# A change to a kernel

A Trainium2 kernel in raw Bass. Each change is traced through the code before it is run; then its result is given, and at the end why.

## The inputs

From the reference program:

~~~python
D_MODEL = 1024
BATCH = 1
SEQ = 512
DEPTH = 2
PLE_DIM = 256
EPS = 1e-6
A_GROUPS = 8
A_WIDTH = D_MODEL
CONV_WIDTH = 3
B_GROUPS = 8
B_WIDTH = D_MODEL
B_GDIM = B_WIDTH // B_GROUPS
B_CHUNK = 128
EVEN_IN = 4 * A_WIDTH + 3 * B_WIDTH
EVEN_MIX = A_WIDTH + B_WIDTH
EVEN_SPLITS = [A_WIDTH, 2 * A_WIDTH, 3 * A_WIDTH, 4 * A_WIDTH,
               4 * A_WIDTH + B_WIDTH, 4 * A_WIDTH + 2 * B_WIDTH]
C_HEADS = 8
C_DQK = D_MODEL // C_HEADS
C_DV = 2 * D_MODEL // C_HEADS
C_QK = C_HEADS * C_DQK
C_WIDTH = C_HEADS * C_DV
C_CHUNK = 128
ODD_IN = 2 * C_QK + 3 * C_WIDTH + 2 * C_HEADS
ODD_SPLITS = [C_QK, 2 * C_QK, 2 * C_QK + C_WIDTH, 2 * C_QK + 2 * C_WIDTH, 2 * C_QK + 3 * C_WIDTH]
N_EVEN = (DEPTH + 1) // 2
N_ODD = DEPTH // 2
kernel_name = 'hybrid_conv_gmlp_mlstm_trunk'
_drawn_inputs = setup_inputs
def setup_inputs(seed: int = 0) -> dict:
    key = jax.random.key(seed)
    ks = jax.random.split(key, 20)
    def nrm(k, shape, scale):
        return scale * jax.random.normal(k, shape, jnp.float32)
    f_bias = jnp.linspace(3.0, 6.0, C_HEADS, dtype=jnp.float32)
    b_if = jnp.concatenate([nrm(ks[16], (N_ODD, C_HEADS), 0.1),
                            f_bias[None, :] + nrm(ks[17], (N_ODD, C_HEADS), 0.1)], axis=-1)
    return {
        'x': nrm(ks[0], (BATCH, SEQ, D_MODEL), 1.0),
        'p': nrm(ks[1], (DEPTH, BATCH, SEQ, PLE_DIM), 1.0),
        'pre_g': 1.0 + nrm(ks[2], (DEPTH, D_MODEL), 0.02),
        'post_g': 1.0 + nrm(ks[3], (DEPTH, D_MODEL), 0.02),
        'ple_g': 1.0 + nrm(ks[4], (DEPTH, D_MODEL), 0.02),
        'w_ple': nrm(ks[5], (DEPTH, PLE_DIM, D_MODEL), PLE_DIM ** -0.5),
        'w_ple_gate': nrm(ks[6], (DEPTH, D_MODEL, D_MODEL), D_MODEL ** -0.5),
        'even_w_in': nrm(ks[7], (N_EVEN, D_MODEL, EVEN_IN), D_MODEL ** -0.5),
        'even_conv_w': nrm(ks[8], (N_EVEN, CONV_WIDTH, A_WIDTH), CONV_WIDTH ** -0.5),
        'even_ln_g': 1.0 + nrm(ks[9], (N_EVEN, B_WIDTH), 0.02),
        'even_ln_b': nrm(ks[10], (N_EVEN, B_WIDTH), 0.02),
        'even_w_s': nrm(ks[11], (N_EVEN, B_GROUPS, B_CHUNK, B_CHUNK), B_CHUNK ** -0.5),
        'even_b_s': nrm(ks[12], (N_EVEN, B_CHUNK, B_GROUPS), 0.1),
        'even_w_out': nrm(ks[13], (N_EVEN, EVEN_MIX, D_MODEL), EVEN_MIX ** -0.5),
        'odd_w_in': nrm(ks[14], (N_ODD, D_MODEL, ODD_IN), D_MODEL ** -0.5),
        'odd_b_if': b_if,
        'odd_mh_g': 1.0 + nrm(ks[15], (N_ODD, C_HEADS, C_DV), 0.02),
        'odd_w_out': nrm(ks[18], (N_ODD, C_WIDTH, D_MODEL), C_WIDTH ** -0.5),
    }
def setup_inputs(seed=0):
    import zlib
    import numpy as np
    out = dict(_drawn_inputs(seed))
    spreads = {}
    factors = {'ple_g': 28.867, 'even_ln_g': 15.351, 'even_ln_b': 15.567, 'odd_mh_g': 26.342}
    for name, (base, spread) in spreads.items():
        noise = np.random.default_rng([zlib.crc32(name.encode()), seed]).standard_normal(out[name].shape)
        drawn = base * np.exp(spread * noise) if base else spread * noise
        out[name] = __import__('jax').numpy.asarray(drawn.astype(out[name].dtype))
    for name, factor in factors.items():
        out[name] = (out[name] * factor).astype(out[name].dtype)
    return out
~~~

## The kernel

This version passes the check below. Parts that the changes do not touch are left out, as marked.

~~~python
import concourse.bass as bass
from concourse import mybir
F32 = mybir.dt.float32
F32R = mybir.dt.float32r
ACT = mybir.ActivationFunctionType
ALU = mybir.AluOpType
P = 128
SEQ = 512
D = 1024
TILES = SEQ // P
KD = D // P
PLE = 256
# ... lines 13 to 19 left out
FIRST = (0, 7)
LEAD = FIRST[1]
LAST = (6, 14)
ORDER_FIRST = (1, 2, 5, 6, 3, 7, 4)
ORDER = (1, 5, 6, 3, 2, 7, 4)
L_PLACE = {p: k for k, p in enumerate(ORDER)}
L_PLACE[21] = L_PLACE[3]
# ... lines 27 to 30 left out
def order(u):
    return PLAIN if u == 0 else ORDER_FIRST if u == LEAD else ORDER
# ... lines 33 to 41 left out
STEPS = [(u, p) for u in range(LEAD) for p in order(u)]
# ... lines 43 to 45 left out
STEPS += [(u, p) for u in range(LEAD, UNITS) for p in order(u)]
STEP = {what: g for g, what in enumerate(STEPS)}
def step_of(u, k):
    return 4 + 7 * (u - 1) + k + (TURN - OUT_STEP if u >= LEAD else 0)
# ... lines 50 to 59 left out
def x_buffer(u):
    return BX if u % 2 else BV if u < LEAD else BA
def a_buffer(u):
    return BA if u <= LEAD else BV
def source(u, p):
# ... lines 65 to 68 left out
    if p == 7 and u == LEAD:
# ... lines 70 to 73 left out
def s6_count(u):
    return 2 * (u - (u >= LEAD))
# ... lines 76 to 93 left out
def slot_ends():
# ... lines 95 to 99 left out
    def full(n):
        ends.append((PRODUCT, n))
    def tail(l):
        for nb in range(2 * l):
            for _ in range(3):
                half()
            full(N_OUT[l] + 4 * nb + 4)
        full(N_PLE[l] + 8)
        for nb in range(2):
            half()
            full(N_GATE[l] + 4 * nb + 4)
# ... lines 111 to 117 left out
A_GATE = [8, 24]
V_OUT = [0, 8]
def trunk(nc, x, p_in, slots, gif_w, g_rows, ln_rows, w_mix, b_mix, conv_w, gate_bias, head_g, out):
    base = (nc.sbuf_base + 63) // 64 * 64
    KB = 1024
    def region(at, *spec):
        made = []
        for name, shape, dtype in spec:
# ... lines 126 to 128 left out
            made.append(nc.alloc_sbuf_tensor_at(name, shape, dtype, offset=at))
            at += (size + 31) // 32 * 32
        assert at <= nc.sbuf_usable_end, at
# ... lines 132 to 134 left out
    L_AT = R_AT + 40 * KB
    H_AT = L_AT + 64 * KB
    SCALED_AT = H_AT + 16 * KB
    SQUARE_AT = SCALED_AT + 8 * KB
    Y_AT = SQUARE_AT + 4 * KB
    SMALL_AT = Y_AT + 32 * KB
    (ident, sums, rstds, conv_sb, head_g_sb, bias_sb, minus_half, eps_tile, b_tok, bn_out, bn_mv,
     sc, mask, den, rcp, rcp2, msq, fac, ssn, sel, num) = region(
        SMALL_AT, ("ident", [P, P], F32), ("sums", [P, 64], F32), ("rstds", [P, 64], F32),
# ... lines 144 to 150 left out
    scaled, square = region(SCALED_AT, ("scaled", [P, 2, D], F32), ("square", [P, D], F32))
# ... lines 152 to 154 left out
    l_hi, l_lo = region(L_AT, ("l_hi", [P, 7, 4, 2 * P], F32R), ("l_lo", [P, 7, 4, 2 * P], F32R))
    y32, = region(Y_AT, ("y32", [P, 16, SEQ], F32))
    v_even, = region(Y_AT + 16 * KB, ("v_even", [P, 8, TILES, P], F32))
    lefts = [region(Y_AT, ("f11", [P, 4, 2 * P], F32), ("f21", [P, 4, 2 * P], F32),
# ... lines 159 to 185 left out
    ple = [region(L_AT + at * KB, (f"ple{t}", [P, D], F32))[0] for t, at in enumerate((12, 20, 40, 48))]
# ... lines 187 to 211 left out
    bank = [nc.alloc_psum_tensor(f"bank{b}", [P, SEQ], F32) for b in range(8)]
# ... lines 213 to 223 left out
    act_freed = sem("act_freed")
# ... lines 225 to 298 left out
    first_xt = sem("first_xt")
    lhs_hi = {p: sem(f"lhs_hi{p}") for p in (1, 2, 4, 5, 6, 3, 7, 21)}
    lhs_lo = {p: sem(f"lhs_lo{p}") for p in (1, 2, 4, 5, 6, 3, 7, 21)}
    full_ready = {p: sem(f"full{p}_ready") for p in (11, 21, 12, 5, 7, 6, 3)}
# ... lines 303 to 366 left out
    def out_raw(h, p):
        x, y = y32[:, 8 * h:8 * h + 4], y32[:, 8 * h + 4:8 * h + 8]
        first, second = slice(0, 2 * P), slice(2 * P, SEQ)
# ... lines 370 to 378 left out
    def _(sp):
        def load(s, wait=True):
# ... lines 381 to 388 left out
        sp.dma_start(scaled[0:1, 1], g_rows[0:1, :]).then_inc(g_in, 16)
        sp.dma_start(h[:, 0], x[0:P, :]).then_inc(x_in[0], 16)
        sp.dma_start(h[:, 1], x[P:2 * P, :]).then_inc(x_in[1], 16)
        for half in range(2):
            c = slice(half * SLOT // 2, (half + 1) * SLOT // 2)
# ... lines 394 to 410 left out
        def fill(ph):
# ... lines 412 to 416 left out
            for u in range(max(FIRST[ph], 1), LAST[ph] + 1):
                more = u < LAST[ph]
                lead = u == LEAD
# ... lines 420 to 521 left out
        for half in range(2):
            c = slice(half * SEQ, (half + 1) * SEQ)
# ... lines 524 to 526 left out
        for half in range(2):
            c = slice(SEQ + half * 2 * P, SEQ + (half + 1) * 2 * P)
# ... lines 529 to 532 left out
    def _(pool):
# ... lines 534 to 538 left out
        link(pool.memset(ident[:, :], 0.0))
        pool.affine_select(out=ident[:, :], in_=ident[:, :], compare_op=ALU.not_equal, fill=1.0, base=0,
# ... lines 541 to 559 left out
        def late_sums(u):
            pool.wait_ge(w7_lo_ready, split_done(u, 6))
            add_in(u, B21, x_buffer(u), added_in[4])
            if u != LEAD:
# ... lines 564 to 613 left out
        pool.wait_ge(a_in, 16 * LEAD)
        add_in(LEAD, B11, BA, added_in[5])
        pool.wait_ge(w7_lo_ready, split_done(LEAD, 1))
        add_in(LEAD, B12, BX, s6_added)
# ... lines 618 to 620 left out
        add_in(LEAD, B22, BX, s6_added)
# ... lines 622 to 631 left out
        add_in(LEAD, B22, BV, added_in[7])
# ... lines 633 to 649 left out
    def _(act):
        def hi(s):
# ... lines 652 to 654 left out
            for half in range(2):
                c = slice(half * SLOT // 2, (half + 1) * SLOT // 2)
                act.activation(w7_hi[:, slot_ring(s), c], raw[:, r, c], ACT.Copy).then_inc(hi_ready, 1)
# ... lines 658 to 660 left out
        def square_any(src, dst, done, n=SEQ):
# ... lines 662 to 667 left out
        def x_high(e, t):
            for q in range(2):
                act.wait_ge(xt_ready, 2 * e + q + 1)
                act.activation(x_hi[:, 4 * q:4 * q + 4, t * P:(t + 1) * P],
                               bank[norm_bank(e // 4, t) + q][:, :].rearrange("p (k c) -> p k c", k=4),
                               ACT.Copy).then_inc(xhi_ready, 1)
        def hi7(g):
# ... lines 675 to 690 left out
            else:
# ... lines 692 to 703 left out
                if p == 6 and u == LEAD:
                    act.wait_ge(s6_added, 32)
            wait_ring_free(act, g)
            for half in range(2):
                c = slice(half * SLOT // 2, (half + 1) * SLOT // 2)
                if p == 6 and u != LEAD and u < OUT:
                    act.wait_ge(s6_sum, s6_count(u) + half - 1)
                act.activation(w7_hi[:, ring(g), c], raw7[:, source(u, p), c], ACT.Copy).then_inc(w7_hi_ready, 1)
        def first_high(half):
            c = slice(half * SLOT // 2, (half + 1) * SLOT // 2)
            act.wait_ge(w_first[half], 16)
            act.activation(w7_hi[:, ring(0), c], raw7[:, BX, c], ACT.Copy).then_inc(w7_hi_ready, 1)
        def x_squares(t):
            act.wait_ge(x_in[t], 16)
            c = 24 + 2 * t
            square_any(h[:, t], sums[:, c:c + 1], first_sum, D)
        def four(q):
            return q[:, :].rearrange("p (k c) -> p k c", k=4)
        def left(ph, t, q, p, full):
            b = bank[left_bank(ph, t) + q]
            at = slice((t % 2) * P, (t % 2 + 1) * P)
            act.wait_ge(first_xt, 8 * ph + 2 * t + q + 1)
            if p:
                act.activation(l_hi[:, L_PLACE[p], :, at], four(b), ACT.Copy).then_inc(lhs_hi[p], 1)
            if full:
                dst = lefts[ph][{11: 0, 21: 1, 12: 2}[full]]
                act.activation(dst[:, :, at], four(b), ACT.Copy).then_inc(full_ready[full], 1)
        def left_sum(ph, p):
            src = lefts[ph][{5: 3, 6: 0, 3: 2, 7: 1}[p]]
            act.wait_ge(full_ready[p], 2 * ph + 2 if p == 5 else ph + 1)
# ... lines 734 to 739 stand in the diff
                p = ((1, 2) if t < 2 else (21, 4))[q]
                act.wait_ge(first_xt, 2 * t + q + 1)
                act.activation(l_hi[:, L_PLACE[p], :, at], four(bank[left_bank(0, t) + q]),
                               ACT.Copy).then_inc(lhs_hi[p], 1)
        def first_full(t):
            at = slice((t % 2) * P, (t % 2 + 1) * P)
            for q, (p, full, dst) in enumerate(((1, 11, 0), (2, 12, 2)) if t < 2 else ((21, 21, 1),)):
                act.wait_ge(lhs_lo[p], t % 2 + 1)
                act.activation(lefts[0][dst][:, :, at], four(bank[left_bank(0, t) + q]),
                               ACT.Copy).then_inc(full_ready[full], 1)
        x_squares(0)
        x_squares(1)
        first_high(0)
        first_left(0, (0,))
        first_high(1)
        first_left(0, (1,))
        first_left(1)
        x_squares(2)
        hi7(1)
        first_full(0)
        x_squares(3)
        first_full(1)
        first_left(2)
        first_full(2)
        first_left(3)
# ... lines 765 to 771 stand in the diff
            act.wait_ge(prod_done, 2 * STEP[u, 5] + tp + 1)
            if u == FIRST[1]:
                act.wait_ge(full_ready[3], 2)
                act.wait_ge(lhs_lo[6], 2)
            elif u and KIND[u - 1] in "vq":
                act.wait_ge(s5_made, 2 * (u - 1) + tp + 1)
            elif u:
                act.wait_ge(s5_free, s5_used(u - 1, tp))
            act.activation(s5[:, tp], c_of(tp)[:, :], ACT.Copy).then_inc(s5_copied, 1)
        def v_copy0(half, tile):
            if tile == 3:
                act.wait_ge(prod_done, 2 * STEP[0, 22 if half else 21] + 2)
# ... lines 784 to 786 left out
            act.activation(v_even[:, 4 * half:4 * half + 4, tile, :], four(bank[4 * half + tile]),
                           ACT.Copy).then_inc(done, 1)
        def ac_copy(u, p, src, tp):
# ... lines 790 to 794 left out
            act.activation(ac_s[:, tp], src(tp)[:, 0:2 * P], ACT.Copy).then_inc(ac_ready, 1)
# ... lines 796 to 811 left out
        def conv_copy(n):
# ... lines 813 to 817 left out
            act.activation(y32[:, n], bank[6][:, :], ACT.Copy, scale=conv_sb[:, 2, n:n + 1]).then_inc(tap_ready, 1)
            act.activation(conv_in[:, n % 2, 2:], bank[6][:, :], ACT.Copy).then_inc(conv_ready, 1)
        def mixed(g):
            act.wait_ge(ybt_ready, g + 1)
            act.activation(y32[:, 8 + g], mixt_bank(g)[:, :], ACT.Copy, scale=0.5).then_inc(y32_b, 1)
        def out_high(h, p):
# ... lines 824 to 835 left out
            act.activation(l_hi[:, place], out_raw(h, p), ACT.Copy).then_inc(yhi_ready, 1)
        def y_high(tile):
# ... lines 838 to 842 left out
            act.activation(y0_tiles(tile, 1)[0], y32[:, tile:tile + 1], ACT.Copy).then_inc(yhi_ready, 1)
        hi7(2)
        for p in (5, 6, 7):
            left_sum(0, p)
# ... lines 847 to 852 left out
        left_sum(0, 3)
# ... lines 854 to 892 left out
        def p_high(l):
            for q in range(2):
# ... lines 895 to 897 left out
                act.activation(p_hi[l][:, q, :], p_sb[l][:, q, :], ACT.Copy).then_inc(phi_ready, 1)
# ... lines 899 to 902 left out
        def ple_copy(l, nb, t):
            act.wait_ge(product_ready, N_PLE[l] + PLE_ORDER[l].index((nb, t)) + 1)
            act.activation(ple[t][:, nb * SEQ:(nb + 1) * SEQ], bank[t][:, :], ACT.Copy).then_inc(act_freed, 1)
        def out_b_copy(tp):
            act.wait_ge(prod_done, 2 * STEP[OUT + 1, 1] + tp + 1)
            act.wait_ge(b_free, 2 * LAST[0] + tp + 1)
            act.activation(b_of(tp)[:, :], a_of(tp)[:, :], ACT.Copy).then_inc(out_b_copied, 1)
        def out_s5_copy(tp):
            act.wait_ge(prod_done, 2 * STEP[OUT + 1, 5] + tp + 1)
            act.wait_ge(s5_free, s5_used(LAST[0], tp))
            act.activation(s5[:, tp], c_of(tp)[:, :], ACT.Copy).then_inc(out_s5_copied, 1)
# ... lines 914 to 1019 left out
        def tail(l):
# ... lines 1021 to 1025 left out
            def tanh(nb, t):
# ... lines 1027 to 1030 left out
                act.activation(tanh_g[:, k % 2], bank[4 * nb + t][:, :], ACT.Tanh,
                               scale=0.5).then_inc(act_freed, 1)
            def last_tanh(half):
                c = slice(half * 2 * P, (half + 1) * 2 * P)
                act.wait_ge(product_ready, N_GATE[1] + 8 + half)
                act.wait_ge(gated_ready, 8 + 4 + 2)
                act.activation(tanh_g[:, 1, c], bank[LAST_GATE[half]][:, 0:2 * P], ACT.Tanh, scale=0.5).then_inc(act_freed, 1)
            def next_norm(t, half):
                if l == 0:
                    act.wait_ge(gated_ready, 4 * half + t + 1)
                    h_square(4 + t, t, half)
            hi(s + 2)
            hi(s + 3)
            for t in range(TILES):
                tanh(0, t)
            for t in range(TILES):
                next_norm(t, 0)
            if l == 0:
                hi7(TURN)
            tanh(1, 0)
            if l == 0:
                hi7(TURN + 1)
            tanh(1, 1)
# ... lines 1054 to 1069 stand in the diff
                hi7(TURN + 2)
                left(1, 2, 0, None, 21)
# ... lines 1072 to 1077 stand in the diff
            act.wait_ge(prod_done, 2 * STEP[7 + 2 * j, 3] + tp + 1)
            if j:
                act.wait_ge(num_ready, 8 * j - 4 + tp + 1)
            else:
                act.wait_ge(h_out, 16 * TILES)
            act.activation(v_odd[:, tp, :, 0:DV], c_of(tp)[:, :].rearrange("p (a c) -> p a c", a=2),
                           ACT.Copy).then_inc(c_free, 1)
        def q_copy(j, t):
            u, tp = 7 + 2 * j, t % 2
            act.wait_ge(prod_done, 2 * STEP[u, 2 if t < 2 else 4] + tp + 1)
            if j and t < 2:
                act.wait_ge(qkt_ready, 4 * j)
            if j and t == 1:
# ... lines 1091 to 1095 left out
            act.activation(q_tok(j, t), src[:, :], ACT.Copy).then_inc(freed, 1)
        def qk_copy(j, t):
            act.wait_ge(qkt_ready, 4 * j + t + 1)
            act.activation(qk[:, :, t * P:(t + 1) * P], four(bank[6 + t % 2]), ACT.Copy).then_inc(qk_ready, 1)
        def weights(j, n):
# ... lines 1101 to 1106 left out
            for a in range(2):
                act.activation(kw[:, n, a], q_tok(j, n)[:, (2 * a + 1) * P:(2 * a + 2) * P], ACT.Copy,
# ... lines 1109 to 1115 left out
        def num_copy(x, n, b):
# ... lines 1117 to 1119 left out
            act.activation(num[:, x % 2, n, :], bank[b][:, 0:DV + 1], ACT.Copy).then_inc(num_copied, 1)
# ... lines 1121 to 1141 left out
        def y_copy(x, f, b):
            act.wait_ge(yt_ready, 2 * x + f + 1)
            act.activation(y32[:, 2 * x + f], bank[b][:, :], ACT.Copy,
# ... lines 1145 to 1154 left out
        def scales():
            act.wait_ge(rowst_ready, 1)
            for kind, func in ((SC_C, ACT.Copy), (SC_E, ACT.Exp), (SC_W, ACT.Exp)):
                act.activation(sc[:, kind].rearrange("p n h -> p (n h)"), bank[7][:, 32 * kind:32 * kind + 32],
                               func).then_inc(sc_ready, 1)
            act.activation(sc[:, SC_D, 0:2].rearrange("p n h -> p (n h)"), bank[7][:, 96:112], ACT.Copy)\
               .then_inc(sc_ready, 1)
        def odd_tail(q):
            if q == 0:
                for tp in range(2):
                    z_tanh(3, 2 + tp)
                    o_tanh(3, 2 + tp)
                num_copy(6, 2, 6)
                num_copy(6, 3, 7)
                scale_rows(7, 4)
                exponents(7)
            if q == 1:
                for n, b in enumerate(LAST_NUM):
                    num_copy(7, n, b)
            if q == 2:
                for a in range(2):
                    for f in range(2):
# ... lines 1177 to 1183 stand in the diff
        left_sum(1, 7)
        for t in range(2):
            q_copy(0, t)
        hi7(TURN + 4)
        for tp in range(2):
            s5_copy(7, tp)
        hi7(TURN + 5)
        hi7(TURN + 6)
        for tp in range(2):
            v_copy(0, tp)
        hi7(TURN + 7)
        log_decay()
# ... lines 1196 to 1286 left out
    def _(dve):
        def lo(s):
            r, _ = raw_of(s)
            wait_slot_free(dve, s)
            for half in range(2):
                c = slice(half * SLOT // 2, (half + 1) * SLOT // 2)
                dve.wait_ge(hi_ready, 2 * s + half + 1)
                dve.tensor_tensor(w7_lo[:, slot_ring(s), c], raw[:, r, c], w7_hi[:, slot_ring(s), c].bitcast(F32),
                                  ALU.subtract).then_inc(lo_ready, 1)
# ... lines 1296 to 1300 left out
        def normalise(e, t, g):
# ... lines 1302 to 1306 left out
            dve.scalar_tensor_tensor(scaled[:, t % 2], h[:, t], rstds[:, e:e + 1], g[:, :], ALU.mult,
                                     ALU.mult).then_inc(scaled_ready, 1)
        def x_low(e, t):
            for q in range(2):
                dve.wait_ge(xhi_ready, 2 * e + q + 1)
                at = (slice(None), slice(4 * q, 4 * q + 4), slice(t * P, (t + 1) * P))
                dve.tensor_tensor(x_lo[at], bank[norm_bank(e // 4, t) + q][:, :].rearrange("p (k c) -> p k c", k=4),
                                  x_hi[at].bitcast(F32), ALU.subtract).then_inc(xlo_ready, 1)
        def lo7(g, halves=range(2)):
            wait_ring_free(dve, g)
            for half in halves:
                c = slice(half * SLOT // 2, (half + 1) * SLOT // 2)
                dve.wait_ge(w7_hi_ready, 2 * g + half + 1)
                dve.tensor_tensor(w7_lo[:, ring(g), c], raw7[:, source(*STEPS[g]), c],
                                  w7_hi[:, ring(g), c].bitcast(F32), ALU.subtract).then_inc(w7_lo_ready, 1)
        def add(u, p, dst, one, two, done):
            for half in range(2):
                c = slice(half * SLOT // 2, (half + 1) * SLOT // 2)
# ... lines 1325 to 1327 left out
            dve.wait_ge(y_raw_in, 16 * (u + 1))
            dve.wait_ge(w7_lo_ready, split_done(u, 1))
            add(u, 6, x_buffer(u), a_buffer(u), BY, s6_sum)
        def first_norm(t):
            dve.wait_ge(first_rstd, t + 1)
            if t >= 2:
                dve.wait_ge(first_xt, 2 * t - 2)
            dve.scalar_tensor_tensor(scaled[:, t % 2], h[:, t], rstds[:, 12 + t:13 + t], g_first[:, :], ALU.mult,
                                     ALU.mult).then_inc(first_scaled, 1)
        def four(q):
            return q[:, :].rearrange("p (k c) -> p k c", k=4)
        def left(ph, t, q, p):
# ... lines 1340 to 1346 stand in the diff
        def less(ph, t):
            _, f21, _, f5 = lefts[ph]
            b = bank[left_bank(ph, t) + 1]
            at = slice((t % 2) * P, (t % 2 + 1) * P)
            dve.wait_ge(full_ready[21], 2 * ph + t % 2 + 1)
            dve.wait_ge(first_xt, 8 * ph + 2 * t + 2)
            dve.tensor_tensor(f5[:, :, at], f21[:, :, at], four(b), ALU.subtract).then_inc(full_ready[5], 1)
        def left_sum(ph, p):
            src = lefts[ph][{5: 3, 6: 0, 3: 2, 7: 1}[p]]
            dve.wait_ge(lhs_hi[p], ph + 1)
            if p == 3 and ph == 0:
# ... lines 1358 to 1363 stand in the diff
            dve.wait_ge(full_ready[5], 2 * ph + 2)
            dve.tensor_tensor(f21[:, :, :], f11[:, :, :], f21[:, :, :], ALU.subtract).then_inc(full_ready[7], 1)
        def left_6(ph):
            f11, _, _, f5 = lefts[ph]
            dve.wait_ge(full_ready[7], ph + 1)
            dve.tensor_tensor(f11[:, :, :], f5[:, :, :], f11[:, :, :], ALU.subtract).then_inc(full_ready[6], 1)
            dve.wait_ge(full_ready[6], ph + 1)
        def left_3(ph):
            f11, _, f12, _ = lefts[ph]
            dve.wait_ge(full_ready[12], 2 * ph + 2)
            dve.tensor_tensor(f12[:, :, :], f11[:, :, :], f12[:, :, :], ALU.add).then_inc(full_ready[3], 1)
        for half in range(2):
# ... lines 1376 to 1378 left out
        def first_low(half):
            c = slice(half * SLOT // 2, (half + 1) * SLOT // 2)
            dve.wait_ge(w7_hi_ready, half + 1)
            dve.tensor_tensor(w7_lo[:, ring(0), c], raw7[:, BX, c], w7_hi[:, ring(0), c].bitcast(F32),
                              ALU.subtract).then_inc(w7_lo_ready, 1)
# ... lines 1384 to 1386 left out
        left(0, 0, 0, 1)
        first_low(1)
        left(0, 1, 0, 1)
        left(0, 0, 1, 2)
        first_norm(2)
        lo7(1)
        left(0, 1, 1, 2)
        first_norm(3)
        for t in (2, 3):
            left(0, t, 0, 21)
            left(0, t, 1, 4)
            less(0, t)
        def c_make(u, tp):
            dve.wait_ge(s5_copied, 2 * (u - 1) + tp + 1)
            dve.wait_ge(prod_done, 2 * STEP[u, 6] + tp + 1)
            dve.tensor_tensor(c_of(tp)[:, :], s5[:, tp], b_of(tp)[:, :], ALU.subtract).then_inc(c_made, 1)
        def s5_make(u, tp):
            dve.wait_ge(prod_done, 2 * STEP[u, 7] + tp + 1)
            dve.wait_ge(c_made, 2 * (u - 1) + tp + 1)
            if KIND[u] == "q":
                if u > FIRST[1]:
                    dve.wait_ge(num_ready, 8 * ((u - 7) // 2) - 4 + 2 + tp + 1)
                dve.tensor_tensor(v_odd[:, 2 + tp, :, 0:DV], s5[:, tp].rearrange("p (a c) -> p a c", a=2),
                                  b_of(tp)[:, :].rearrange("p (a c) -> p a c", a=2),
                                  ALU.subtract).then_inc(s5_made, 1)
            elif KIND[u] == "v":
                dve.tensor_tensor(v_even[:, 4:8, 2 + tp, :], s5[:, tp].rearrange("p (g c) -> p g c", g=4),
                                  four(b_of(tp)), ALU.subtract).then_inc(s5_made, 1)
            else:
                dve.tensor_tensor(s5[:, tp], s5[:, tp], b_of(tp)[:, :], ALU.subtract).then_inc(s5_made, 1)
# ... lines 1417 to 1420 left out
        def ln_apply(n):
# ... lines 1422 to 1427 left out
            step(dve.scalar_tensor_tensor(v, v, bn_mv[:, t, 0:1], g, ALU.subtract, ALU.mult))
# ... lines 1429 to 1467 left out
        def out_less(h, p):
# ... lines 1469 to 1475 left out
            dst, one, two, op = {5: (left5[:, h], x2, y2, ALU.subtract), 7: (x2, x1, x2, ALU.subtract),
                                 6: (x1, left5[:, h], x1, ALU.subtract), 3: (y1, x1, y1, ALU.add)}[p]
            dve.tensor_tensor(dst, one, two, op).then_inc(out_sum, 1)
        def out_low(h, p):
            place = OUT_PLACE[h, p]
            dve.wait_ge(yhi_ready, out_left_count(h, p))
            dve.tensor_tensor(l_lo[:, place], out_raw(h, p), l_hi[:, place].bitcast(F32),
                              ALU.subtract).then_inc(y_ready, 1)
        def y_low(tile):
            dve.wait_ge(yhi_ready, len(OUT_LEFTS) + tile + 1)
            dve.tensor_tensor(y0_tiles(tile, 1)[1], y32[:, tile:tile + 1],
                              y0_tiles(tile, 1)[0].bitcast(F32), ALU.subtract).then_inc(y_ready, 1)
        lo7(2)
        left_sum(0, 5)
        left_7(0)
        left_6(0)
        left_sum(0, 6)
        left_sum(0, 7)
# ... lines 1494 to 1499 left out
        left_3(0)
# ... lines 1501 to 1506 left out
        left_sum(0, 3)
# ... lines 1508 to 1575 left out
        for tp in range(2):
            wide_silu(LAST[0], b_of, tp, 2 + tp, b_free)
            gu_make(LAST[0], s5[:, tp], tp, 2 + tp, b_free, s5_free)
        def p_low(l):
            for q in range(2):
                dve.wait_ge(phi_ready, 2 * l + q + 1)
                dve.tensor_tensor(p_lo[l][:, q, :], p_sb[l][:, q, :], p_hi[l][:, q, :].bitcast(F32),
                                  ALU.subtract).then_inc(plo_ready, 1)
        def residual(l, t, term=gated[:, :, :].rearrange("p a c -> p (a c)")):
            dve.wait_ge(post_rstd, 4 * l + t + 1)
            for nb in range(2):
                c = slice(nb * SEQ, (nb + 1) * SEQ)
# ... lines 1588 to 1593 left out
        def out_c_make(tp):
            dve.wait_ge(out_s5_copied, tp + 1)
            dve.wait_ge(prod_done, 2 * STEP[OUT + 1, 6] + tp + 1)
            dve.tensor_tensor(c_of(tp)[:, :], s5[:, tp], b_of(tp)[:, :], ALU.subtract).then_inc(out_c_made, 1)
        def out_d_make(tp):
# ... lines 1599 to 1602 left out
            dve.tensor_tensor(bank[6 + tp][:, :], s5[:, tp], b_of(tp)[:, :], ALU.subtract).then_inc(out_d_made, 1)
        def out_steps():
# ... lines 1605 to 1641 left out
            residual(0, 0, scaled[:, 1])
            residual(0, 1, scaled[:, 1])
# ... lines 1644 to 1683 left out
        def tail(l):
# ... lines 1685 to 1689 left out
            def gate(nb, t):
                k = 8 * l + 4 * nb + t
                c = slice(nb * SEQ, (nb + 1) * SEQ)
                dve.wait_ge(act_freed, A_GATE[l] + 4 * nb + t + 1)
# ... lines 1694 to 1700 left out
            if l == 0:
                dve.wait_ge(gw_in, 16)
                step(dve.tensor_copy(g_hi[:, :, :], g_raw[:, :, :]))
                step(dve.tensor_tensor(g_lo[:, :, :], g_raw[:, :, :], g_hi[:, :, :].bitcast(F32), ALU.subtract))
# ... lines 1705 to 1709 left out
            if l == 1:
                for t in range(TILES - 1):
                    gate(1, t)
                for half in range(2):
                    c = slice(half * 2 * P, (half + 1) * 2 * P)
                    at = slice(SEQ + half * 2 * P, SEQ + (half + 1) * 2 * P)
                    dve.wait_ge(act_freed, A_GATE[1] + 8 + half)
                    step(dve.scalar_tensor_tensor(gated[:, 1, c], tanh_g[:, 1, c], 1.0, ple[3][:, at], ALU.add,
                                                  ALU.mult))
                    dve.scalar_tensor_tensor(h[:, 3, at], gated[:, 1, c], 0.5, h[:, 3, at], ALU.mult,
                                             ALU.add).then_inc(gated_ready, 1)
                return
            lo7(TURN)
            gate(1, 0)
            lo7(TURN + 1, (0,))
            gate(1, 1)
            lo7(TURN + 1, (1,))
# ... lines 1727 to 1743 stand in the diff
            j, a = x // 2, x % 2
            if x == 0:
                dve.wait_ge(wt_ready, 2)
                dve.wait_ge(sc_ready, 4)
            dve.wait_ge(qk_ready, 4 * j + 4)
            dve.wait_ge(isc_ready, x + 1)
            step(dve.scalar_tensor_tensor(q_in[:, :, :], qk[:, 2 * a, P:SEQ].rearrange("p (n t) -> p n t", n=3),
                                          float(P) ** -0.5, expo[:, P:SEQ].rearrange("p (n t) -> p n t", n=3),
                                          ALU.mult, ALU.mult))
            for n in range(TILES):
                dve.scalar_tensor_tensor(expo[:, n * P:(n + 1) * P], bank[b][:, n * P:(n + 1) * P],
                                         sc[:, SC_C, n, x:x + 1], mask[:, :], ALU.add,
# ... lines 1756 to 1803 left out
        def one_head(x):
            if x:
                dve.wait_ge(r_ready, x)
            dve.tensor_scalar(selm[:, :], ident[:, :], 0.0, sel[:, x:x + 1], ALU.mult,
                              ALU.add).then_inc(selm_ready, 1)
        chunk = [slice(n * P, (n + 1) * P) for n in range(TILES)]
        def gate_rows():
# ... lines 1811 to 1824 left out
            step(dve.tensor_copy(sel[0:8, :], ident[0:8, 0:8]))
            step(dve.tensor_copy(sel[32:40, :], ident[32:40, 32:40]))
        def gate_sums():
            dve.wait_ge(gif_act, 2)
            step(dve.tensor_tensor(rows[:, R_F], rows[:, R_F], rows[:, R_T], ALU.subtract))
# ... lines 1830 to 1833 left out
            step(dve.tensor_tensor(rows[:, R_C], rows[:, R_I], rows[:, R_B], ALU.subtract))
        def gate_maxima(n):
# ... lines 1836 to 1842 left out
            step(dve.tensor_scalar(tok_rows[:, SC_C, chunk[n]], rows[:, R_C, chunk[n]], m_prev[:, n:n + 1], None,
                                   ALU.subtract))
            step(dve.tensor_scalar(tok_rows[:, SC_W, chunk[n]], rows[:, R_C, chunk[n]], rows[:, R_M, end:end + 1],
                                   None, ALU.subtract))
        def gate_ends():
            dve.scalar_tensor_tensor(tok_rows[:, SC_E], rows[:, R_B], -1.0, rows[:, R_M], ALU.mult,
                                     ALU.subtract).then_inc(gif_ready, 1)
            step(dve.tensor_copy(r2[0:8, :], rows[:, R_X]))
            step(dve.tensor_tensor(r2[32:40, :], rows[:, R_X], r2[0:8, :].bitcast(F32), ALU.subtract))
        def gate_decays():
            dve.wait_ge(gif_act, 3)
            for n in range(2):
                dve.tensor_scalar(diag[:, n], ident[0:8, 0:8], decay8[:, n + 1:n + 2], None,
                                  ALU.mult).then_inc(rows_ready, 1)
        def odd_tail(q):
# ... lines 1858 to 1860 left out
                    o_gate(3, 2 + tp)
                head_norm(6)
                scaled_args(7, 4)
                make_state(7, 0, 5)
                make_state(7, 1, 7)
                probs(7, 6)
                make_state(7, 2, 5)
                head_scale(6)
            if q == 1:
                head_norm(7)
            if q == 2:
                for tile in range(12, 16):
# ... lines 1873 to 1883 stand in the diff
        c_make(7, 0)
        c_make(7, 1)
        lo7(TURN + 5)
        lo7(TURN + 6)
        gate_rows()
        s5_make(7, 0)
        lo7(TURN + 7)
        s5_make(7, 1)
        gate_sums()
        lo7(TURN + 8)
        s6_add(8)
        gate_maxima(0)
# ... lines 1896 to 1979 left out
    def _(pe):
# ... lines 1981 to 1983 left out
        def token_tile(s, t, b, left, k0, ks, start, stop, cols=SEQ, at=0):
            l = int(s >= S_OUT[1])
            w = [q[:, slot_ring(s)].rearrange("p (k c) -> p k c", k=ks) for q in (w7_hi, w7_lo)]
            tt = slice(t * P, (t + 1) * P)
            for k in range(ks):
                if t == 0 and at == 0 and k % (ks // 2) == 0:
                    half_ready(s, k // (ks // 2))
                c = slice(at, at + SEQ)
                if left is None:
                    left_hi, left_lo = [q[:, 0, tt] for q in y0_tiles(k0 + k, 1)]
                else:
                    left_hi, left_lo = [q[:, k0 + k, tt] for q in left]
# ... lines 1996 to 2001 left out
        def last_tile(s, q):
            w = [m[:, slot_ring(s)].rearrange("p (k c) -> p k c", k=4) for m in (w7_hi, w7_lo)]
            tt = slice(3 * P, 4 * P)
            if q == 0:
                pe.wait_ge(act_freed, A_GATE[1] + 4)
            for half, b in enumerate(LAST_GATE):
                c = slice(half * 2 * P, (half + 1) * 2 * P)
# ... lines 2009 to 2018 left out
        def transpose_x(l, t):
            pe.wait_ge(scaled_ready, 8 * l + t + 1)
            for q in range(2):
                if t >= 2:
                    pe.wait_ge(xlo_ready, 2 * (4 * l + t - 2) + q + 1)
                if t == 1 and l == 0:
                    pe.wait_ge(xlo_ready, q + 1)
                for k in range(4):
                    done = pe.transpose(bank[norm_bank(l, t) + q][:, k * P:(k + 1) * P],
                                        scaled[:, t % 2, (4 * q + k) * P:(4 * q + k + 1) * P], ident[:, :])
                done.then_inc(xt_ready, 1)
        def first_transpose(ph, t):
# ... lines 2031 to 2037 stand in the diff
            else:
                pe.wait_ge(first_scaled, t + 1)
                if t >= 2:
                    pe.wait_ge(lhs_lo[1], t - 1)
                    pe.wait_ge(lhs_lo[2], t - 1)
                    pe.wait_ge(full_ready[11], t - 1)
                    pe.wait_ge(full_ready[12], t - 1)
            for q in range(2):
                for k in range(4):
# ... lines 2047 to 2069 stand in the diff
                pe.wait_ge(c_made, 2 * (u - 1) + tp + 1)
            if p == 4:
                pe.wait_ge(s5_made, 2 * u + tp + 1)
            dst = {1: a_of, 2: a_of, 5: c_of, 3: c_of, 6: b_of, 7: b_of, 4: b_of}[p](tp)
# ... lines 2074 to 2079 stand in the diff
                left_hi, left_lo = l_hi[:, L_PLACE[p], k, tt], l_lo[:, L_PLACE[p], k, tt]
                pe.matmul(dst[:, :], left_hi, w7_hi[:, r, c], start=(first and k == 0), stop=False,
                          skip_group_check=True)
                pe.matmul(dst[:, :], left_hi, w7_lo[:, r, c], start=False, stop=False, skip_group_check=True)
                done = pe.matmul(dst[:, :], left_lo, w7_hi[:, r, c], start=False, stop=(k == 3),
                                 skip_group_check=True)
            done.then_inc(prod_done, 1)
        def out_product(h, p, tp):
            g = STEP[OUT + h, p]
            r = ring(g)
            place = OUT_PLACE[h, p]
            if tp == 0:
# ... lines 2092 to 2105 left out
            tt = slice(tp * P, (tp + 1) * P)
            for k in range(4):
                if tp == 0 and k % 2 == 0:
                    pe.wait_ge(w7_lo_ready, 2 * g + k // 2 + 1)
                c = slice(k * SEQ, (k + 1) * SEQ)
                left_hi, left_lo = l_hi[:, place, k, tt], l_lo[:, place, k, tt]
# ... lines 2112 to 2117 left out
        def plain(p, t):
            g = STEP[0, p]
            l = {11: (1, 21), 12: (1, 21), 21: (2, 4), 22: (2, 4)}[p][t // 2]
            pe.wait_ge(lhs_lo[l], t % 2 + 1)
            first = p in (11, 12)
            dst = bank[t + (0 if p in (11, 21) else 4)]
            if p == 12 and t == 0:
                pe.wait_ge(full_ready[21], 2)
                pe.wait_ge(full_ready[5], 2)
                pe.wait_ge(lhs_lo[4], 2)
            tt = slice((t % 2) * P, (t % 2 + 1) * P)
            for k in range(4):
                if t == 0 and k % 2 == 0:
                    pe.wait_ge(w7_lo_ready, 2 * g + k // 2 + 1)
                c = slice(k * SEQ, (k + 1) * SEQ)
                left_hi, left_lo = l_hi[:, L_PLACE[l], k, tt], l_lo[:, L_PLACE[l], k, tt]
# ... lines 2134 to 2141 left out
        def conv_transposes(n):
# ... lines 2143 to 2148 left out
            for t in range(TILES):
                done = pe.transpose(bank[6][:, t * P:(t + 1) * P], z_tok[:, t, f * P:(f + 1) * P], ident[:, :])
# ... lines 2151 to 2155 left out
            for t in range(TILES):
                done = pe.transpose(bank[7][:, t * P:(t + 1) * P], g_tok[:, t, f * P:(f + 1) * P], ident[:, :])
# ... lines 2158 to 2169 left out
        def mix_transposes(g):
# ... lines 2171 to 2177 left out
            for n in range(TILES):
                done = pe.transpose(mixt_bank(g)[:, n * P:(n + 1) * P], yb[:, g % 2, n * P:(n + 1) * P], ident[:, :])
            done.then_inc(ybt_ready, 1)
        def warming(n):
            for _ in range(n):
                done = pe.matmul(b_of(0)[:, 0:P], ident[:, :], ident[:, :], start=True, stop=True)
# ... lines 2184 to 2186 left out
        for half in range(2):
            pe.matmul(bank[half][:, :], mask[0:1, :], scaled[0:1, 1, half * SEQ:(half + 1) * SEQ], start=True,
                      stop=True).then_inc(g_spread, 1)
        warming(6)
        first_transpose(0, 0)
        warming(6).then_inc(warm, 1)
        first_transpose(0, 1)
        plain(11, 0)
        plain(11, 1)
        first_transpose(0, 2)
        plain(21, 0)
        first_transpose(0, 3)
# ... lines 2199 to 2217 left out
        for g in range(step_of(1, 0), OUT_STEP):
# ... lines 2219 to 2227 left out
            for tp in range(2):
                product(u, p, tp)
# ... lines 2230 to 2260 left out
        def tail(l):
# ... lines 2262 to 2264 left out
            def ple_tile(nb, t):
                if nb == 0:
                    pe.wait_ge(dve_freed, V_OUT[l] + 2 * t + 1)
                else:
                    pe.wait_ge(act_freed, A_PLE[l] + PLE_ORDER[l].index((0, t)) + 1)
                if t == 0 and nb == 0:
                    pe.wait_ge(plo_ready, 2 * l + 2)
                done = token_tile(s, t, t, (p_hi[l], p_lo[l]), 0, 2, True, True, at=nb * SEQ)
# ... lines 2273 to 2295 left out
            for nb in range(2):
                for q in range(2):
                    sl = s + 2 * nb + q
                    for t in range(TILES):
                        if q == 0 and nb == 0:
                            pe.wait_ge(xlo_ready, 2 * (4 * l + t) + 2)
                            pe.wait_ge(act_freed, A_PLE[l] + PLE_ORDER[l].index((1, t)) + 1)
# ... lines 2303 to 2312 left out
        def gate_weights():
            pe.wait_ge(gw_ready, 2)
            pe.wait_ge(lhs_lo[7], 2)
            pe.wait_ge(full_ready[5], 4)
            pe.wait_ge(lhs_lo[4], 4)
            direct, negated = (g_hi, g_lo), (ng_hi, ng_lo)
            for half, parts in enumerate((((1, direct, 0), (2, direct, 4)),
                                          ((1, direct, 0), (7, negated, 0), (4, direct, 4)))):
                dst = bank[6][0:40, half * 2 * P:(half + 1) * 2 * P]
                for n, (p, (w_high, w_low), k0) in enumerate(parts):
                    for k in range(4):
                        start, stop = n == 0 and k == 0, n == len(parts) - 1 and k == 3
                        left_hi, left_lo = l_hi[:, L_PLACE[p], k], l_lo[:, L_PLACE[p], k]
# ... lines 2326 to 2329 left out
        def transpose_qk(j, t):
            u, tp = 7 + 2 * j, t % 2
            pe.wait_ge(a_free if t < 2 else b_free, 2 * u + tp + 1)
            for c in range(4):
                done = pe.transpose(bank[6 + tp][:, c * P:(c + 1) * P], q_tok(j, t)[:, c * P:(c + 1) * P],
                                    ident[:, :])
            done.then_inc(qkt_ready, 1)
        def transpose_rows():
            pe.wait_ge(rows_ready, 2)
            for kind in range(3):
                for n in range(TILES):
                    c = 32 * kind + 8 * n
                    pe.transpose(bank[7][:, c:c + 8], tok_rows[:, kind, n * P:(n + 1) * P], ident[0:8, 0:8])
# ... lines 2343 to 2354 left out
        def scores(x, b):
            j, a = x // 2, x % 2
            pe.wait_ge(qk_ready, 4 * j + 4)
            for n in range(TILES):
                c = slice(n * P, (n + 1) * P)
# ... lines 2360 to 2372 left out
        def transpose_head(x, f, b):
            pe.wait_ge(hc_ready, 4 * x + 4)
            for n in range(TILES):
                done = pe.transpose(bank[b][:, n * P:(n + 1) * P], num[:, x % 2, n, f * P:(f + 1) * P], ident[:, :])
# ... lines 2377 to 2459 left out
        def odd_end(i):
# ... lines 2461 to 2482 left out
                pe.wait_ge(state_ready, 3 * 7 + 2)
                head_tile(7, 1, LAST_NUM[1])
            if i == 6:
                pe.wait_ge(state_ready, 3 * 7 + 3)
                head_tile(7, 2, LAST_NUM[2])
                head_tile(7, 3, LAST_NUM[3])
            if i in (7, 8):
                pe.wait_ge(num_used, 4 * 7 + i - 6)
                transpose_head(6, i - 7, LAST_Y[0][i - 7])
            if i == 10:
                for f in range(2):
                    pe.wait_ge(num_used, 4 * 7 + 3 + f)
# ... lines 2495 to 2504 stand in the diff
            j = (u - FIRST[1]) // 2
            for tp in range(2):
                product(u, p, tp)
                (qv_piece if KIND[u] == "q" else oz_piece)(j, 2 * (g - step_of(u, 0)) + tp)
        tail(1)
    block.__exit__(None, None, None)
PLE_ORDER = [((0, 0), (0, 1), (1, 0), (1, 1), (0, 2), (0, 3), (1, 2), (1, 3)),
             ((0, 0), (0, 1), (0, 2), (1, 0), (1, 1), (0, 3), (1, 2), (1, 3))]
LAST_NUM = (4, 7, 5, 6)
LAST_GATE = (7, 3)
LAST_Y = ((4, 7), (5, 6))
# ... lines 2516 to 2522 stand in the diff
        k = rows.stop // P - rows.start // P
        made.append(w[rows, cols].reshape(k, P, SLOT // k).transpose(1, 0, 2).reshape(P, SLOT))
    def block(w, first, n=256):
        return w[:, first:first + n]
    def tail(l, w_out):
        for nb in range(2):
            for q in range(4):
                token(w_out, slice(512 * q, 512 * q + 512), slice(512 * nb, 512 * nb + 512))
        token(w_ple[l], slice(0, PLE), slice(0, D))
        for nb in range(2):
            for q in range(2):
                token(w_gate[l], slice(512 * q, 512 * q + 512), slice(512 * nb, 512 * nb + 512))
    a_b, a_c, a_x, a_gate, b_u, b_v, b_gate = [D * n for n in range(7)]
    def quarters(c1, c2):
        for half in (slice(0, SEQ), slice(SEQ, D)):
            for c in (c1, c2):
                token(c, half, slice(0, SEQ))
# ... lines 2540 to 2546 left out
    for j in range(4):
        quarters(np.concatenate([block(odd_in, at + P * (2 * j + a), P) for a in range(2) for at in (q0, k0)],
# ... lines 2549 to 2586 left out
~~~

## The check

Each version is built for the chip and then run in the instruction-level simulator with its race detector on. The run must end, and the outputs must be finite and agree with the reference within bounds. A version can fail by a data race, a semaphore race, a deadlock, NaN or inf, wrong values, a read of memory that it has not written, or a refusal by the build. The simulator fills memory that was never written with NaN and refuses most reads of bytes that still belong to an earlier tile.

## Change 1, to the kernel above

~~~diff
--- before.py
+++ after.py
@@ -734,6 +734,10 @@
             if p == 3 and ph == 0:
                 act.wait_ge(prod_done, 2 * STEP[0, 12] + 2)
             act.activation(l_hi[:, L_PLACE[p]], src[:, :, :], ACT.Copy).then_inc(lhs_hi[p], 1)
+        def left_half(t):
+            at = slice(t * P, (t + 1) * P)
+            act.wait_ge(full_ready[5], 2 + t + 1)
+            act.activation(l_hi[:, L_PLACE[5], :, at], lefts[1][3][:, :, at], ACT.Copy).then_inc(lhs_hi[5], 1)
         def first_left(t, parts=range(2)):
             at = slice((t % 2) * P, (t % 2 + 1) * P)
             for q in parts:
@@ -765,7 +769,9 @@
         first_full(3)
         def b_copy(u, tp):
             act.wait_ge(prod_done, 2 * STEP[u, 1] + tp + 1)
-            if u != LEAD:
+            if u == LEAD:
+                act.wait_ge(lhs_lo[1 if tp == 0 else 2], 3)
+            else:
                 act.wait_ge(b_free, 2 * (u - 1) + tp + 1)
             act.activation(b_of(tp)[:, :], a_of(tp)[:, :], ACT.Copy).then_inc(b_copied, 1)
         def s5_copy(u, tp):
@@ -1054,16 +1060,16 @@
             next_norm(0, 1)
             tanh(1, 2)
             next_norm(1, 1)
-            if l == 0:
-                next_norm(2, 1)
-                left(1, 0, 0, 1, 11)
             if l == 1:
                 last_tanh(0)
                 last_tanh(1)
                 return
             tanh(1, 3)
             if l == 0:
+                left(1, 0, 0, 1, None)
+                next_norm(2, 1)
                 left(1, 0, 1, 2, 12)
+                left(1, 0, 0, None, 11)
                 left(1, 1, 0, 1, 11)
                 next_norm(3, 1)
                 left(1, 1, 1, 2, 12)
@@ -1072,6 +1078,7 @@
                 left(1, 2, 1, 4, None)
                 b_copy(LEAD, 0)
                 left(1, 3, 0, None, 21)
+                left_half(0)
                 left(1, 3, 1, 4, None)
                 b_copy(LEAD, 1)
         def v_copy(j, tp):
@@ -1177,7 +1184,7 @@
                         y_copy(6 + a, f, LAST_Y[a][f])
                         y_high(12 + 2 * a + f)
         tail(0)
-        left_sum(1, 5)
+        left_half(1)
         left_sum(1, 6)
         hi7(TURN + 3)
         left_sum(1, 3)
@@ -1340,7 +1347,7 @@
             b = bank[left_bank(ph, t) + q]
             at = slice((t % 2) * P, (t % 2 + 1) * P)
             dve.wait_ge(lhs_hi[p], 2 * ph + t % 2 + 1)
-            if p in (1, 2) and ph:
+            if p in (1, 2) and ph and t:
                 dve.wait_ge(full_ready[11 if p == 1 else 12], 2 * ph + t + 1)
             dve.tensor_tensor(l_lo[:, L_PLACE[p], :, at], four(b), l_hi[:, L_PLACE[p], :, at].bitcast(F32),
                               ALU.subtract).then_inc(lhs_lo[p], 1)
@@ -1358,6 +1365,11 @@
                 dve.wait_ge(prod_done, 2 * STEP[0, 12] + 2)
             dve.tensor_tensor(l_lo[:, L_PLACE[p]], src[:, :, :], l_hi[:, L_PLACE[p]].bitcast(F32),
                               ALU.subtract).then_inc(lhs_lo[p], 1)
+        def left_half(t):
+            at = slice(t * P, (t + 1) * P)
+            dve.wait_ge(lhs_hi[5], 1 + t + 1)
+            dve.tensor_tensor(l_lo[:, L_PLACE[5], :, at], lefts[1][3][:, :, at],
+                              l_hi[:, L_PLACE[5], :, at].bitcast(F32), ALU.subtract).then_inc(lhs_lo[5], 1)
         def left_7(ph):
             f11, f21, _, f5 = lefts[ph]
             dve.wait_ge(full_ready[11], 2 * ph + 2)
@@ -1727,17 +1739,18 @@
             dve.wait_ge(g_pre_in, 16)
             normalise(4, 0, g_pre)
             gate(1, 2)
+            left(1, 0, 0, 1)
             normalise(5, 1, g_pre)
-            left(1, 0, 0, 1)
             gate(1, 3)
+            left(1, 1, 0, 1)
             normalise(6, 2, g_pre)
             left(1, 0, 1, 2)
-            left(1, 1, 0, 1)
             normalise(7, 3, g_pre)
             left(1, 1, 1, 2)
             left(1, 2, 1, 4)
             less(1, 2)
             lo7(TURN + 2)
+            left_half(0)
             left(1, 3, 1, 4)
             less(1, 3)
         def scaled_args(x, b):
@@ -1873,11 +1886,11 @@
                     y_low(tile)
         tail(0)
         left_7(1)
-        left_sum(1, 5)
+        left_half(1)
         left_6(1)
-        left_3(1)
         left_sum(1, 6)
         lo7(TURN + 3)
+        left_3(1)
         left_sum(1, 3)
         left_sum(1, 7)
         lo7(TURN + 4)
@@ -2031,7 +2044,7 @@
             if ph:
                 pe.wait_ge(scaled_ready, 4 + t + 1)
                 if t < 3:
-                    pe.wait_ge(act_freed, A_GATE[0] + (2, 6, 8)[t])
+                    pe.wait_ge(act_freed, A_GATE[0] + (4, 6, 8)[t])
                 else:
                     for p in (1, 2):
                         pe.wait_ge(lhs_lo[p], 4)
@@ -2047,23 +2060,23 @@
                     done = pe.transpose(bank[left_bank(ph, t) + q][:, k * P:(k + 1) * P],
                                         scaled[:, t % 2, (4 * q + k) * P:(4 * q + k + 1) * P], ident[:, :])
                 done.then_inc(first_xt, 1)
-        def product(u, p, tp):
+        def product(u, p, tp, between=None):
             g = STEP[u, p]
             r = ring(g)
             if u == 1 and p in (5, 6, 3, 7):
                 pe.wait_ge(lhs_lo[p], 1)
             if u == LEAD:
-                pe.wait_ge(lhs_lo[p], 2 + tp + 1 if p in (1, 2, 4) else 2)
-                if p == 1 and tp == 1:
-                    pe.wait_ge(lhs_lo[2], 3)
+                pe.wait_ge(lhs_lo[p], 2 + tp + 1 if p in (1, 2, 4) else 1 + tp + 1 if p == 5 else 2)
             elif p == 1:
                 pe.wait_ge(a_free, 2 * (u - 1) + tp + 1)
             elif p == 5:
                 pe.wait_ge(c_free, 2 * (u - 1) + tp + 1)
             if u == LEAD and p == 5:
-                pe.wait_ge(lhs_lo[4], 2 + tp + 1)
-                pe.wait_ge(full_ready[5], 2 + tp + 1)
-                pe.wait_ge(full_ready[21], 2 + tp + 1)
+                if tp == 0:
+                    pe.wait_ge(full_ready[21], 4)
+                else:
+                    pe.wait_ge(lhs_lo[4], 4)
+                    pe.wait_ge(full_ready[5], 4)
             if p in (2, 6):
                 pe.wait_ge(b_copied, 2 * (u - 1) + tp + 1)
             if p in (3, 7):
@@ -2074,6 +2087,8 @@
             first = p in (1, 5)
             tt = slice(tp * P, (tp + 1) * P)
             for k in range(4):
+                if between and k == 2:
+                    between()
                 if tp == 0 and k % 2 == 0:
                     pe.wait_ge(w7_lo_ready, 2 * g + k // 2 + 1)
                 c = slice(k * SEQ, (k + 1) * SEQ)
@@ -2495,10 +2510,8 @@
                     transpose_head(7, f, LAST_Y[1][f])
         tail(0)
         first_transpose(1, 0)
-        first_transpose(1, 1)
-        product(7, 1, 0)
-        first_transpose(1, 2)
-        product(7, 1, 1)
+        product(7, 1, 0, lambda: first_transpose(1, 1))
+        product(7, 1, 1, lambda: first_transpose(1, 2))
         first_transpose(1, 3)
         for g in range(TURN + 1, len(STEPS)):
             u, p = STEPS[g]
@@ -2516,7 +2529,7 @@
 def norm_bank(l, t):
     return 4 + 2 * (t % 2 if l else int(t == 2))
 def left_bank(ph, t):
-    return (0, 4, 6, 4)[t] if ph else (6 if t % 2 == 0 else 4)
+    return (2, 4, 6, 4)[t] if ph else (6 if t % 2 == 0 else 4)
 def pack_slots(np, even_in, even_out, odd_in, odd_out, w_ple, w_gate):
     made = []
     def token(w, rows, cols):
~~~

### Trace

1. Hunks in diff order.
- ACT gains `left_half(t)`: reads `lefts[1][3]` (f5), writes half of `l_hi` place of 5, increments `lhs_hi[5]`.
- `b_copy` at LEAD waits `lhs_lo[1]` or `lhs_lo[2]` at 3.
- ACT tail reordered: `tanh(1, 3)` first. The lead tile is split into a high copy and a later full copy for 11.
- ACT `left_half(0)` and `left_half(1)` replace `left_sum(1, 5)`.
- DVE `left` waits for `full_ready[11/12]` only if `t` is nonzero in phase 1.
- DVE gains `left_half`, with its tail and later sums reordered.
- PE `first_transpose(1, 0)` waits `act_freed` 8+4 instead of 8+2.
- `product` gets a `between` callback at k == 2 and new waits for p = 5 at LEAD. The wait `lhs_lo[2] >= 3` goes.
- `left_bank(1, 0)` moves from bank 0 to bank 2, so tile 0 uses banks 2 and 3.

2. Counts for operand 5. Phase 0 leaves `lhs_hi[5]` and `lhs_lo[5]` at 1 and `full_ready[5]` at 2. ACT `left_half(0)` waits `full_ready[5] >= 3`, which `less(1, 2)` gives, then sets `lhs_hi[5]` to 2. DVE `left_half(0)` waits for 2 and sets `lhs_lo[5]` to 2. The second half waits 4, then 3, and ends at 3. `product(7, 5, tp)` waits `1 + tp + 1`, or 2 and 3. Each half covers 128 columns, the same columns as `tt`. These match.

3. Does anything overwrite f5 early? `left_7(1)` writes f21 and `left_6(1)` writes f11. Neither writes f5: `left_6(1)` only reads it, and `left_half(1)` reads f5 too. The `ple` tiles sit at L_AT + 12, 20, 40 and 48 KB, which are places 3 and 5 of `l_hi` and `l_lo`. Operand 5 has place 1, so those tiles miss it.

4. Deadlock around `between`. `product(7, 1, 0)` needs `lhs_lo[1] >= 3`. That comes from DVE `left(1, 0, 0, 1)`, after `normalise(4)` and `gate(1, 2)`. It needs ACT's copy, which needs `first_transpose(1, 0)`, placed earlier on PE. At k == 2, `first_transpose(1, 1)` needs `scaled_ready` 6 from `normalise(5)`, which DVE issues before `left(1, 1, 0, 1)`. `product(7, 1, 1)` needs `lhs_lo[1] >= 4`; ACT's copy for it depends only on the finished callback transpose. The callback for t = 2 needs `scaled_ready` 7. `normalise(6)` needs `next_norm(2, 1)`, which ACT places before `left(1, 0, 1, 2, 12)`. ACT `left_half(0)` follows `left(1, 3, 0, None, 21)`, whose transpose needs `lhs_lo[1]` and `lhs_lo[2]` at 4, both earlier on DVE than its `left_half(0)`. No printed cycle appears.

5. Bank reuse before the transposes. The gates of nb = 0 use banks 0 to 3, and `tanh(0, 3)` brings `act_freed` to 12, the new wait. Tiles 1 and 2 use banks 4-5 and 6-7 and wait for 14 and 16. Banks 2 and 3 are therefore free when `first_transpose(1, 0)` starts.

6. Which accumulators use those banks? The bank helpers are left out. The removed tp = 1 wait on `lhs_lo[2]` protected old bank 1, and tp = 0 waited for `lhs_lo[1]`, old bank 0, so `a_of` is banks 0 and 1. The new `b_copy` waits name exactly the readers of banks 2 and 3. This strongly implies `b_of` is banks 2 and 3, with `c_of` at 4 and 5.

7. Product 5 without the old waits: tp = 0 waits `full_ready[21] >= 4`, the reader of tile 3 in bank 4. tp = 1 waits `lhs_lo[4] >= 4` and `full_ready[5] >= 4`, the readers of bank 5. The order is supplied there.

8. Does `b_of` still accumulate correctly? In `product`, `first = p in (1, 5)`, so p = 6 runs `start=False` on `b_of`. It must add to what ACT `b_copy` wrote. The Trainium skill's PSUM page says ACT writes leave `has_written` alone, and a matmul without the first flag overwrites wherever the bit is clear. The bits thus depend on the last PE writes in banks 2 and 3.

9. Before the change those were gate matmuls covering 512 columns, leaving all bits set. Now they are four fp32 transposes per bank, `bank[...][:, k * P:(k + 1) * P]`, k = 0..3. Could they run without the first flag? Then they would add to the gate results already in the bank, and normal reuse of bank 6 for transposes would sum too. The transposes must carry it. The same page says the first flag clears the bits of the whole 2 KiB bank on the written quadrants, and an fp32 transpose then sets its own columns.
- k = 0: bits 0-127 set.
- k = 1: all cleared, 128-255 set.
- k = 2: only 256-383 set.
- k = 3: only 384-511 set, 0-383 clear.

10. Does a later matmul restore the bits before product 6? `ORDER_FIRST` is 1, 2, 5, 6, 3, 7, 4. Products 1 and 2 write `a_of`, and 5 writes `c_of`. `gate_weights` writes bank 6. `b_copy` is ACT. At `product(7, 6, tp)`, k = 0, the first matmul overwrites columns 0-383 and adds only in 384-511. The copied product 1 is lost in three quarters of both `b_of` tiles. `c_make` then computes `s5 - b_of`, and products 7 and 4 continue the damaged sum. The values stay finite and feed q, k and v of the first odd unit. Were `b_of` other banks, this would not arise; those helper lines are unseen.

11. Bank readers: DVE `left(1, 0, 0, 1)` now waits only `lhs_hi[1] >= 3`, while ACT's full copy of 11 reads bank 2 later with no order against it. For bank 3, ACT raises `lhs_hi[2]` and then copies 12 while DVE may read the same bank. The skill counts ACT-read with DVE-read on one bank and quadrant as a collision. Phase 0 orders such reads by `act.wait_ge(lhs_lo[p], t % 2 + 1)`. This is an unordered read pair with no write, so a detector that ignores read pairs stays silent.

12. Overwrite of banks 2 and 3 by `b_copy`: DVE's read is closed by the new `lhs_lo` waits.

13. Weighing. The cleared written-bits corrupt `b_of` on every schedule once `b_of` is banks 2 and 3. The unordered ACT and DVE bank reads are a second possible fault, dependent on whether read pairs count. The counts, queue orders and other bank waits close. The forecast is a run that ends with finite but wrong outputs, with a bank-conflict report as the alternative.

Verdict before the run: it gives wrong values (chance of passing: 14 in 100).

### Result

The version failed with a data race.

~~~text
PsumBankConflict: PSUM bank conflict (core 0): Activation READ(bank2) and the earlier DVE READ(bank2) both use PSUM bank 2, partitions 0-31, and nothing orders them: the earlier instruction is DVE instruction #392 and engine Activation is only synchronized with DVE instructions through #391.
Prior Instruction I-3405 : DVE TensorTensor wait:S[lhs_hi1]>=3 out=[dt.float32r@l_lo_77_set:[[7168, 128], [256, 4], [1, 128]]] in=[dt.float32@bank2_set:[[512, 128], [1, 512]], dt.float32@l_hi_76_set:[[7168, 128], [256, 4], [1, 128]]] op=AluOpType.subtract  update:S[lhs_lo1]++1
Current Instruction I-1430 : ACT Activation wait:S[first_xt]>=9 out=[dt.float32@f11_odd_84_set:[[1024, 128], [256, 4], [1, 128]]] in=[dt.float32@bank2_set:[[512, 128], [1, 512]], 0, 1, 0] func=ActivationFunctionType.Copy  update:S[full11_ready]++1
~~~

## Trying a fix

Step 11: I-3405, `lhs_lo1`'s DVE read, and I-1430, `full11_ready`'s Activation read, share bank2; bank 3 has the same slip. A repair supplies `lhs_lo[1] >= 3` before copy 11 and `full_ready[12] >= 3` before DVE's read. Steps 9 and 10 likely hide next, so tile 0 must leave all written-bits set.

~~~diff
--- before.py
+++ after.py
@@ -1070,4 +1070,5 @@
                 next_norm(2, 1)
                 left(1, 0, 1, 2, 12)
+                act.wait_ge(lhs_lo[1], 3)
                 left(1, 0, 0, None, 11)
                 left(1, 1, 0, 1, 11)
@@ -1348,5 +1349,5 @@
             at = slice((t % 2) * P, (t % 2 + 1) * P)
             dve.wait_ge(lhs_hi[p], 2 * ph + t % 2 + 1)
-            if p in (1, 2) and ph and t:
+            if p in (1, 2) and ph and (t or p == 2):
                 dve.wait_ge(full_ready[11 if p == 1 else 12], 2 * ph + t + 1)
             dve.tensor_tensor(l_lo[:, L_PLACE[p], :, at], four(b), l_hi[:, L_PLACE[p], :, at].bitcast(F32),
@@ -2058,6 +2059,11 @@
             for q in range(2):
                 for k in range(4):
-                    done = pe.transpose(bank[left_bank(ph, t) + q][:, k * P:(k + 1) * P],
-                                        scaled[:, t % 2, (4 * q + k) * P:(4 * q + k + 1) * P], ident[:, :])
+                    dst = bank[left_bank(ph, t) + q][:, k * P:(k + 1) * P]
+                    src = scaled[:, t % 2, (4 * q + k) * P:(4 * q + k + 1) * P]
+                    if ph and t == 0:
+                        done = pe.matmul(dst, src, ident[:, :], start=(k == 0), stop=(k == 3),
+                                         skip_group_check=True)
+                    else:
+                        done = pe.transpose(dst, src, ident[:, :])
                 done.then_inc(first_xt, 1)
         def product(u, p, tp, between=None):
~~~

Both shared-bank reads become ordered; DVE's `left(1, 0, 0, 1)` precedes everything that waits on the later ACT copy, so no cycle appears. For tile 0 the identity matmul gives the same transpose; only k = 0 clears bits, so all 512 columns end set for product 6. A risk is an order in left-out lines, such as the reuse of `scaled`. A pass is more likely than not. Chance of passing: 77 in 100.

The patched version passed the check.

The run confirms that the patched version, which was not run on a chip, passes with both bank pairs ordered. The two waits cure the reported fault. They give up the overlap of ACT's second reads with DVE's reads for tile 0, and the bank 3 wait that the change dropped returns. The written-bit hunk guesses at the left-out `b_of`, and no run tested it alone, so neither that fault nor its cure is proven. Its plain fp32 identity matmul is shown only to stay within the bounds.

## Why change 1 failed

The rule that decides is in the Trainium skill's PSUM page: two engines on one bank and quadrant must be ordered, reads included. That page measured ScalarE and VectorE read pairs raising `PSUM_COLLISION` with mostly wrong data, so these reads, where they overlap on a chip, can return wrong data. Before the change, DVE waited for ACT's full copies of tile 0 through `full_ready[11]` and `full_ready[12]` at 3, so both of ACT's reads of a bank came first.

The trace in hindsight. Step 11 found the exact pair and cited the collision rule. It then left open that "a detector that ignores read pairs stays silent", and step 13 ranked it second. The result reports this PSUM bank conflict as a data race. Phase 0's `act.wait_ge(lhs_lo[p], t % 2 + 1)` puts an ACT read of a bank after a DVE read of it, a sign that such pairs matter. These reads also precede product 6 and any output comparison.

Step 4 said ACT's tile 1 copy depends only on its transpose. ACT's queue also puts `next_norm(2, 1)` and tile 0's copies before it; no cycle results.

Steps 8 to 10 named a second fault, the written bits of banks 2 and 3. The failing run stopped before its effect could show, and no run of the changed version had the bank reads ordered with its transposes unchanged. It is likely real if `b_of` is those banks. In the patched version one clear at k = 0 is followed by pieces that leave all 512 columns set, so that version does not have the fault.

To carry over. When a change splits an ACT read of a PSUM bank into two, or drops a wait between ACT and DVE readers, check that each remaining pair on that bank and quadrant is ordered, since read against read also collides. When several transposes are moved to a bank that later takes a copied seed for a matmul to add to, recount which columns' written bits survive their start flags.
